# A change to a kernel

A Trainium2 kernel in raw Bass. Each change is traced through the code before it is run; then its result is given, and at the end why.

## The inputs

From the reference program:

~~~python
D_MODEL = 1024
BATCH = 1
SEQ = 512
DEPTH = 1
HG_HEADS = 8
HG_DK = 128
HG_DV = 128
HG_CHUNK = 64
RET_HEADS = 4
RET_DK = 256
RET_DV = 512
RET_CHUNK = 128
ROPE_BASE = 10000.0
PEER_HEADS = 8
PEER_NKEYS = 128
PEER_N_EXPERTS = PEER_NKEYS * PEER_NKEYS
PEER_QDIM = 256
PEER_HALF = PEER_QDIM // 2
PEER_TOPK = 16
PEER_BLOCK = 128
NORM_EPS = 1e-6
IN_SIZES = (HG_HEADS * HG_DK, HG_HEADS * HG_DK, HG_HEADS * HG_DV, HG_HEADS * HG_DV,
            RET_HEADS * RET_DK, RET_HEADS * RET_DK, RET_HEADS * RET_DV, RET_HEADS * RET_DV,
            D_MODEL, D_MODEL)
IN_WIDTH = (2 * HG_HEADS * HG_DK + 2 * HG_HEADS * HG_DV + 2 * RET_HEADS * RET_DK
            + 2 * RET_HEADS * RET_DV + 2 * D_MODEL)
CHUNK = 64
Q_BLOCK = 128
MIX = D_MODEL
W_LRU = MIX // 2
LRU_BLOCKS = 8
LRU_BW = W_LRU // LRU_BLOCKS
LRU_C = 8.0
CONV_A = 4
SB_HEADS = 4
SB_DH = MIX // 4 // SB_HEADS
SB_W = SB_HEADS * SB_DH
DF_HEADS = 4
DF_DV = MIX // 4 // DF_HEADS
DF_DQK = DF_DV // 2
CONV_FF = 3
def setup_inputs(seed=0):
    out = dict(first_inputs(seed))
    for name, value in second_inputs(seed + 1).items():
        if name != "x":
            out[name + "_2"] = value
    return out
def setup_inputs(seed=0):
    import zlib
    import numpy as np
    out = dict(_drawn_inputs(seed))
    spreads = {}
    factors = {'hg_norm_w': 3.133,
     'norm1_g_2': 3.236,
     'conv_a_b_2': 8.264,
     'b_rgate_2': 35.489,
     'b_igate_2': 33.208,
     'lam_k1_2': 8.0,
     'subln_g_2': 28.252,
     'norm2_g_2': 11.278,
     'conv_ff_b_2': 23.251,
     'final_g_2': 22.973}
    for name, (base, spread) in spreads.items():
        noise = np.random.default_rng([zlib.crc32(name.encode()), seed]).standard_normal(out[name].shape)
        drawn = base * np.exp(spread * noise) if base else spread * noise
        out[name] = __import__('jax').numpy.asarray(drawn.astype(out[name].dtype))
    for name, factor in factors.items():
        out[name] = (out[name] * factor).astype(out[name].dtype)
    return out
~~~

## The kernel

This version passes the check below. Parts that the changes do not touch are left out, as marked.

~~~python
import numpy as np
import concourse.bass as bass
from concourse import mybir
F32 = mybir.dt.float32
F32R = mybir.dt.float32r
U32 = mybir.dt.uint32
ACT = mybir.ActivationFunctionType
ALU = mybir.AluOpType
AX = mybir.AxisListType
P = 128
D = 1024
T = 512
KT = D // P
TT = T // P
DB = TT - 1
DT = DB * P
EPS = 1e-6
HG_HEADS, HG_DK = 8, 128
RET_HEADS, RET_DK, RET_DV = 4, 256, 512
PEER_HEADS, TOPK, NKEYS = 8, 16, 128
CHOICES = PEER_HEADS * TOPK
FULL_ROWS, SHORT = 4, 4
CANDS = FULL_ROWS * TOPK + (TOPK - FULL_ROWS) * SHORT
GROUP = 32
CHOICE_TILES = 30
MERGE_PARTS = 16
SHARES_AT = 7
PART = CHOICES // MERGE_PARTS
KEY_SLOTS = 4
UNITS = NKEYS // 2
AHEAD = 4
# ... lines 32 to 37 stand in the diff
CHUNKS = CHOICES // CHUNK
HELD_ROWS = 4
LRU_TILES = 4
SB_HEADS, SB_DH = 4, 64
DF_HEADS, DF_DV, DF_DQK = 4, 64, 32
FF = 2816
FF_TILES = FF // P
PLAIN_BANK = (0, 1, 5, 6, 0, 1)
UP_RING = (0, 1, 5, 6)
LAM_INIT = 0.8 - 0.6 * float(np.exp(-0.3 * 0))
LEVELS = [0, 64, 32, 16, 8, 4, 2, 1]
VEC = {}
_at = 0
for _name, _n in (("norm_mix", 8), ("bounds", 16), ("hg_norm", 8), ("norm_ffn", 8), ("final", 8),
                  ("norm1", 8), ("conv_a_w", 16), ("conv_a_b", 4), ("b_r", 4), ("b_i", 4), ("lam", 4),
                  ("subln", 1), ("norm2", 8), ("conv_ff_w", 3 * 2 * FF_TILES), ("conv_ff_b", 2 * FF_TILES),
                  ("final2", 8), ("lam_qk", 128)):
    VEC[_name] = (_at, _n)
    _at += _n
N_VEC = _at
TAB = {}
_at = 0
for _name, _n in (("identity", 128), ("later", 128), ("earlier", 128), ("halves", 128), ("iota16", 16), ("iota128", 128),
                  ("cos", 512), ("sin", 512), ("decay", RET_HEADS * 512), ("scan_keep", 512), ("distance", 512), ("levels", 8 * 128)):
    TAB[_name] = (_at, _n)
    _at += _n
N_TAB = _at
STREAM = (("hf", 8), ("hq", 8), ("hi", 8), ("rqk", 16), ("rv", 16), ("gates", 16), ("hg", 8), ("w_hg", 8),
          ("rg", 16), ("w_ret", 16), ("w_out", 8), ("peer_q", 16), ("experts", 256),
          ("in_2", 12), ("values_2", 4), ("late_2", 4), ("out_2", 8), ("up", 44), ("down", 22))
N_STREAM = sum(n for _, n in STREAM)
RAW = 4
FIRST_SUMS = 5
DENSE_BANK = ((2, 3, 0), (5, 6, 7))
def sums_of_unit(u):
    n = UNITS - 1 - FIRST_SUMS
    return range(max(u - FIRST_SUMS, 0) * CHOICES // n, min(max(u + 1 - FIRST_SUMS, 0) * CHOICES // n, CHOICES))
class Count:
    def __init__(self, eng, passed):
        self.eng, self.passed, self.base, self.loops = eng, passed, {}, []
    def alone(self):
        if self.loops:
            self.eng.sem_inc(self.passed, 1)
    def due(self, sem, n=1, back=0):
        self.base[sem.name] = self.base.get(sem.name, 0) + n
        value = least = self.base[sem.name] - back
        for reg, deltas, first in self.loops:
            step = deltas.get(sem.name, 0)
            if step:
                value = value + reg * step
                least += step * first
        assert least >= 0 or isinstance(value, int), sem.name
        return max(value, 0) if isinstance(value, int) else value
    def once(self, body, *args):
        before = dict(self.base)
        body(*args)
        self.delta = {s: v - before.get(s, 0) for s, v in self.base.items() if v != before.get(s, 0)}
    def loop(self, first, end, body):
        start, delta = dict(self.base), self.delta
        self.alone()
        self.base = {s: v - first * delta.get(s, 0) for s, v in start.items()}
        with self.eng.Fori(first, end) as i:
            self.loops.append((i, delta, first))
            body(i)
            self.loops.pop()
        self.base = {s: v + (end - first) * delta.get(s, 0) for s, v in start.items()}
    def repeat(self, n, body):
        self.once(body, 0)
        if n > 1:
            self.loop(1, n, body)
def build(nc, x, weights, vectors, tables, keys, lru_gates, out):
    top = nc.sbuf_base + (-nc.sbuf_base) % 64
    limit = nc.sbuf_usable_end
    def place(name, shape, at, dtype=F32):
        size = int(np.prod(shape[1:])) * 4
        assert top + at + size <= limit, (name, top + at + size, limit)
        return nc.alloc_sbuf_tensor_at(name, shape, dtype, offset=top + at)
    KB = 1024
    w_raw = place("w_raw", [P, RAW, 1024], 0)
    w_hi = place("w_hi", [P, 2, 1024], 16 * KB, F32R)
# ... lines 118 to 180 left out
    pick = place("pick", [P, CHOICES, TOPK], SMALL + 2 * KB)
    S1 = A0 + 96 * KB
    top_s = place("top_s", [P, 16, TOPK], S1)
    top_u = place("top_u", [P, 16, TOPK], S1 + KB, U32)
    best_s = place("best_s", [P, PEER_HEADS, TOPK], S1 + 3 * KB)
# ... lines 186 to 190 left out
    gate_at = place("gate_row_of_choice", [P, DB, CHOICES], S1 + 8 * KB, U32)
    gate_of = place("gate_of_choice", [P, DB, CHOICES], S1 + 10 * KB)
# ... lines 193 to 203 left out
    dense = place("dense_sums", [P, DB, 1024], A0 + 44 * KB)
# ... lines 205 to 263 left out
    gates_added = [sem(f"gates_added{n}") for n in range(DB)]
# ... lines 265 to 303 left out
    weighted, ew_ready, x_added, lam_by_dve = (sem(n) for n in (
        "weighted", "ew_ready", "x_added", "lam_by_dve"))
# ... lines 306 to 348 left out
    def _(sp):
# ... lines 350 to 363 left out
        copies = iter([(g, half, pair) for g in range(NKEYS // GROUP) for half in range(2) for pair in range(GROUP // 2)])
        def copy_values():
            g, half, pair = next(copies)
            tile = weights[START["experts"] + g * (2 * GROUP) + GROUP + half * (GROUP // 2) + pair, :, :]
            key = g * GROUP + 2 * pair
            sp.dma_start(values[key:key + 2, :, half, :].rearrange("e p n -> p e n"),
# ... lines 370 to 377 left out
        for n, tile in enumerate(early):
            load(tile, n % RAW)
            if COPY_FROM <= n < COPY_FROM + NKEYS:
                copy_values()
            clear = n - CLEAR_FROM
            if clear == 0:
                sp.wait_ge(consts_set, 3)
            if 0 <= clear < CLEARS:
                some = NKEYS // CLEARS
                sp.dma_start(gates[clear * some:clear * some + some, :, :].rearrange("e k t -> k e t"),
                             zeros[:].unsqueeze(1).to_broadcast((P, some, DT))).then_inc(gates_cleared, 16)
        def first_layer(g):
            def four(i):
                for s in range(RAW):
                    load(g * (2 * GROUP) + (i * RAW + (START["experts"] + s)), s)
            c.repeat(GROUP // RAW, four)
        c.repeat(NKEYS // GROUP, first_layer)
        def load_unit(g, i, u, first):
            sp.wait_ge(weighted, c.due(weighted, 2, back=2 * AHEAD))
            for e in range(2):
                key, slot = i * (2 * AHEAD) + (g * GROUP + 2 * u + e), 2 * u + e
                sp.dma_start(act_in[:, slot, :], acts[bass.ds(key, 1), :, 0:DT].rearrange("a p n -> (a p) n")).then_inc(key_in[u], 16)
                sp.dma_start(g_in[:, slot, :], gates[bass.ds(key, 1), :, :].rearrange("a k t -> (a k) t")).then_inc(key_in[u], 16)
            if first and u >= AHEAD // 2:
                sp.wait_ge(tile_done, VALUES)
            sp.wait_ge(split_done, c.due(split_done, 2, back=RAW if first and u < AHEAD // 2 else 2 * AHEAD))
            for half in range(2):
                tile = i * AHEAD + (START["experts"] + g * (2 * GROUP) + GROUP + half * (GROUP // 2) + u)
                sp.dma_start(raw_slot(2 * u + half), weights[bass.ds(tile, 1), :, :].rearrange("a p n -> (a p) n")).then_inc(raw_loaded[u], 16)
        for n in range(DB):
            sp.wait_ge(gates_added[n], 16 * CHOICES)
        for g in range(NKEYS // GROUP):
            for p in range(2):
                sp.wait_ge(act_spilled[p], c.due(act_spilled[p], 16 * GROUP // 2))
            def units(i, first=False):
                for u in range(AHEAD):
                    load_unit(g, i, u, first)
            c.once(units, 0, g == 0)
            c.loop(1, GROUP // (2 * AHEAD), units)
        load_run(START["in_2"], 4)
        load_run(START["in_2"] + 8, 4)
        load_run(START["values_2"], 4)
        load_run(START["in_2"] + 4, 4)
        load_run(START["late_2"], 4)
        rest = N_STREAM - START["out_2"]
        load_run(START["out_2"], rest - rest % RAW)
        for s in range(rest % RAW):
            load(N_STREAM - rest % RAW + s, s)
        def store(first, end):
            sp.dma_start(out[:, first:end, :], final[:, first:end, :]).then_inc(out_done, 16)
        sp.wait_ge(final_done, 2)
        store(0, 2)
        sp.wait_ge(last_by_pool, KT // 2 + 2)
        store(5, 7)
        sp.wait_ge(final_done, 4)
        store(2, 4)
        sp.wait_ge(last_by_pool, KT // 2 + 3)
        store(7, 8)
        sp.wait_ge(final_done, 5)
        store(4, 5)
        sp.wait_ge(out_done, 16 * 5)
    @block.gpsimd
    def _(pool):
        c = Count(pool, pool_passed)
        one_col = ones[:, 0:1]
        pool.wait_ge(consts_set, 2)
        def split(slot, held=2):
            pair = slot % 2
            pool.wait_ge(raw_loaded[slot], c.due(raw_loaded[slot], 16))
            pool.wait_ge(tile_done, c.due(tile_done, 1, back=held))
            nc.gpsimd.tensor_tensor(w_hi[:, pair, :], w_raw[:, slot, :], one_col.to_broadcast((P, 1024)), ALU.mult).then_inc(hi_split, 1)
            pool.wait_ge(hi_split, c.due(hi_split))
            nc.gpsimd.tensor_tensor(w_lo[:, pair, :], w_raw[:, slot, :], f32(w_hi[:, pair, :]), ALU.subtract).then_inc(split_done, 1)
            pool.wait_ge(split_done, c.due(split_done))
        def four(i):
            for s in range(RAW):
                split(s)
        c.repeat(START["experts"] // RAW, four)
        gate_words = gates.rearrange("e k (t one) -> (e k t) one", one=1)
        def add_gates(n):
            for j in range(CHOICES):
                if j % PART == 0:
# ... lines 460 to 465 stand in the diff
        pool.wait_ge(gates_cleared, 16 * CLEARS)
        for n in range(DB):
            add_gates(n)
        value_rows = values.rearrange("e p half n -> (e p) (half n)")
        act_words = acts.rearrange("e p (t one) -> (e p t) one", one=1)
        def fetch_rows(j):
            if j >= ROW_SLOTS:
                pool.wait_ge(row_summed, j - j % 2 - ROW_SLOTS + 2)
            pool.indirect_dma_start(
                out=row_slot[j % ROW_SLOTS][:], out_offset=None, in_=value_rows,
                in_offset=bass.IndirectOffsetOnAxis(ap=v_row[:, j:j + 1], axis=0)).then_inc(v_row_in[j // 2 % PAIR_SLOTS], 16)
        def fetch_acts(n):
            if n > 1:
                pool.wait_ge(rows_ready, DB * MERGE_PARTS + 1 + (n - 1))
            for j in range(n * CHUNK, n * CHUNK + CHUNK):
                pool.indirect_dma_start(
                    out=row_act[:, j:j + 1], out_offset=None, in_=act_words,
                    in_offset=bass.IndirectOffsetOnAxis(ap=act_row[:, j:j + 1], axis=0)).then_inc(row_act_in[n % 2], 16)
        pool.wait_ge(rows_ready, DB * MERGE_PARTS + 1)
        pool.wait_ge(values_copied, 16 * NKEYS)
        for j in range(HELD_ROWS):
            fetch_rows(j)
        for p in range(2):
            pool.wait_ge(act_spilled[p], 16 * NKEYS // 2)
        fetch_acts(0)
        for j in range(HELD_ROWS, CHUNK):
            fetch_rows(j)
        for n in range(1, CHUNKS):
            fetch_acts(n)
            for j in range(n * CHUNK, n * CHUNK + CHUNK):
                fetch_rows(j)
        for s in range(RAW):
            c.due(raw_loaded[s], 16 * 2 * NKEYS // RAW)
        c.due(tile_done, 2 * NKEYS)
        tile = START["experts"] + 2 * NKEYS
        pool.wait_ge(split_done, c.due(split_done, 2 * NKEYS))
        c.repeat((START["out_2"] - tile) // RAW, four)
        def held_split(p):
            slot = 2 + p
            hi, lo = w_held[p]
            pool.wait_ge(raw_loaded[slot], c.due(raw_loaded[slot], 16))
            c.due(tile_done)
            if p == 0:
                pool.wait_ge(sb_z_done, TT * SB_HEADS)
                pool.wait_ge(df_p_ready, TT * 3 + 2)
            else:
                pool.wait_ge(df_s_done, TT * DF_HEADS)
                pool.wait_ge(sb_w_ready, SB_HEADS)
            nc.gpsimd.tensor_tensor(hi[:], w_raw[:, slot, :], one_col.to_broadcast((P, 1024)), ALU.mult).then_inc(hi_split, 1)
            pool.wait_ge(hi_split, c.due(hi_split))
            nc.gpsimd.tensor_tensor(lo[:], w_raw[:, slot, :], f32(hi[:]), ALU.subtract).then_inc(split_done, 1)
            pool.wait_ge(split_done, c.due(split_done))
        pool.wait_ge(sb_sp_ready, 3)
        split(0)
        pool.wait_ge(df_s_done, TT * 3 + 3)
        split(1)
        held_split(0)
        held_split(1)
        split(0, 4)
        split(1, 4)
        split(2)
        split(3)
        c.repeat((N_STREAM - START["up"]) // RAW, four)
        for s in range((N_STREAM - START["up"]) % RAW):
            split(s)
        for j in range(0, KT, 2):
            pool.wait_ge(last_by_act, j + 2)
            nc.gpsimd.tensor_tensor(last_sq[:, j, :], last_sq[:, j, :], last_sq[:, j + 1, :], ALU.add).then_inc(last_by_pool, 1)
        pool.wait_ge(rstd_f_ready, 2)
        for k in range(5, KT):
            pool.wait_ge(last_by_act, KT + k + 1)
            nc.gpsimd.tensor_tensor(final[:, k, :], resid[:, k, :], rstd[:], ALU.mult).then_inc(last_by_pool, 1)
    @block.tensor
    def _(pe):
        c = Count(pe, pe_passed)
        mm = nc.tensor.matmul
        def settle():
            pe.wait_ge(acc_read_act, c.due(acc_read_act, 0))
            pe.wait_ge(acc_read_dve, c.due(acc_read_dve, 0))
            pe.wait_ge(tok_read, c.due(tok_read, 0))
# ... lines 546 to 549 left out
        def tile_fm(p, rhs_hi, rhs_lo, acc, first=True, last=True):
            pe.wait_ge(split_done, c.due(split_done))
            for k in range(KT):
                col = slice(k * P, (k + 1) * P)
                ins = three(acc, w_hi[:, p, col], w_lo[:, p, col], rhs_hi[:, k, :], rhs_lo[:, k, :],
# ... lines 555 to 565 left out
        def first_plain(acc, in_banks):
# ... lines 567 to 570 left out
            for k in range(KT):
                col = slice(k * P, (k + 1) * P)
                pe.wait_ge(plain_hi, c.due(plain_hi))
                mm(acc, w_hi[:, 0, col], h_hi[:, k, :], start=k == 0, stop=False)
                mm(acc, w_lo[:, 0, col], h_hi[:, k, :], start=False, stop=False)
# ... lines 576 to 579 left out
        def last_plain(p, acc):
            pe.wait_ge(split_done, c.due(split_done))
            for k in range(KT):
                col = slice(k * P, (k + 1) * P)
                ins = three(acc, w_hi[:, p, col], w_lo[:, p, col], h_hi[:, k, :], h_lo[:, k, :], k == 0, k == KT - 1)
# ... lines 585 to 587 left out
        def first_normed(p, acc):
            pe.wait_ge(split_done, c.due(split_done))
            for k in range(KT):
                col = slice(k * P, (k + 1) * P)
                pe.wait_ge(h_ready, c.due(h_ready))
                ins = three(acc, w_hi[:, p, col], w_lo[:, p, col], h_hi[:, k, :], h_lo[:, k, :], k == 0, k == KT - 1)
# ... lines 594 to 597 left out
        def plain_fm(plain, sum_after, in_banks=False):
            before = c.due(plain_read, plain) - plain
            for u in range(plain):
# ... lines 601 to 605 left out
                elif u < plain - 1:
# ... lines 607 to 628 left out
        def group_tm(between=None, at=2, fresh=False, between_at=2):
            for j in range(4):
# ... lines 631 to 633 left out
                for k2 in range(2):
                    k = 2 * j + k2
                    col = slice(k2 * 512, k2 * 512 + 512)
                    for tt in range(TT):
                        tok = slice(tt * P, tt * P + P)
# ... lines 639 to 641 left out
                        mm(o, h_hi[:, k, tok], w_hi[:, j % 2, col], start=k == 0, stop=False)
                        mm(o, h_hi[:, k, tok], w_lo[:, j % 2, col], start=False, stop=False)
                        ins = mm(o, h_lo[:, k, tok], w_hi[:, j % 2, col], start=False, stop=k == KT - 1)
# ... lines 645 to 655 left out
        def tile_part(p, acc, part):
# ... lines 657 to 659 left out
            for k in (2 * part, 2 * part + 1):
                col = slice(k * P, (k + 1) * P)
                ins = three(acc, w_hi[:, p, col], w_lo[:, p, col], h_hi[:, k, :], h_lo[:, k, :], k == 0, k == KT - 1)
            if part == 3:
                ins.then_inc(tile_done, 1)
        def hgrn_head(i, p, after_level):
            def level(lhs, rhs, l):
                pe.wait_ge(lev_read, c.due(lev_read, 1, back=2))
                for j in range(TT):
                    tok = slice(j * P, j * P + P)
                    if l == 0:
                        ins = mm(bank[2][:, tok], lhs[:, tok], rhs[:, tok], start=j == 0, stop=j == TT - 1)
                    else:
                        w = LEVELS[l]
                        right = rhs[:, tok].rearrange("p (b n) -> p b n", n=2 * w)[:, :, w:2 * w]
                        ins = mm(bank[2 + l % 2][:, j * (P // 2):(j + 1) * (P // 2)], lhs[:, tok], right, start=j == 0, stop=j == TT - 1)
# ... lines 676 to 726 left out
            for m in range(4):
                pe.wait_ge(ret_o_read, c.due(ret_o_read, 1, back=2))
                for j in range(TT):
                    ins = mm(bank[4 + m % 2][:, j * P:T], rvh[:, j, m * P:m * P + P], ratt[:, j * 512:j * 512 + T - j * P],
                             start=j == 0, stop=j == TT - 1)
                ins.then_inc(ret_o_done, 1)
            for m in range(4):
                if m == 2:
                    tiles_fm(2, h_hi, h_lo, acc_read_act)
                pe.wait_ge(sq_done, c.due(sq_done))
                mm(bank[6][:], ones[:], sq[:, m % 2, :], start=m == 0, stop=m == 3).then_inc(sq_used, 1)
        c.repeat(RET_HEADS, ret_head)
        pe.wait_ge(ret_o_read, c.due(ret_o_read, 0))
        dense_fm(24, h_hi, h_lo, gated)
        for n in range(2):
            pe.wait_ge(gated, c.due(gated, 0, back=1 - n))
            tile_fm(n, oh_hi, oh_lo, bank[n][:])
        c.due(acc_read_dve, 2)
        tiles_fm(6, oh_hi, oh_lo, acc_read_dve)
        def ret_tile(half, acc):
            pe.wait_ge(split_done, c.due(split_done))
            for k in range(KT):
                col = slice(k * P, (k + 1) * P)
                ins = three(acc, w_hi[:, half, col], w_lo[:, half, col], or_hi[:, k % TT, 2 * half + k // TT, :], or_lo[:, half * KT + k, :],
                            half == 0 and k == 0, half == 1 and k == KT - 1)
            ins.then_inc(tile_done, 1)
        def two_deep(i):
            for n in range(2):
                pe.wait_ge(merged, c.due(merged, 1, back=2))
                for half in range(2):
                    ret_tile(half, bank[n][:])
        for n in range(2):
            pe.wait_ge(acc_read_dve, c.due(acc_read_dve, 0, back=1 - n))
            c.due(merged, 1)
            for half in range(2):
                ret_tile(half, bank[n][:])
        c.repeat(3, two_deep)
        settle()
        for n in range(KT):
            pe.wait_ge(acc_read_dve, c.due(acc_read_dve, 1, back=2))
            if n:
                tile_fm(n % 2, m_hi, m_lo, bank[n % 2][:])
            else:
                pe.wait_ge(split_done, c.due(split_done))
                pe.wait_ge(merged, c.due(merged, 0, back=1))
                for k in range(KT):
                    if k == KT - 1:
                        pe.wait_ge(merged, c.due(merged, 0))
                    col = slice(k * P, (k + 1) * P)
                    ins = three(bank[0][:], w_hi[:, 0, col], w_lo[:, 0, col], m_hi[:, k, :], m_lo[:, k, :], k == 0, k == KT - 1)
                ins.then_inc(tile_done, 1)
        pe.wait_ge(acc_read_dve, c.due(acc_read_dve, 0, back=1))
        fresh_fm(16, 4, 0, acc_read_act)
        settle()
        pe.wait_ge(masks_keys_lru_in, 48)
        for tt in range(TT):
            pe.wait_ge(score_read, c.due(score_read, 4, back=8))
            for n in range(16):
                ins = mm(score_bank(tt, n // 4)[:, n % 4 * P:n % 4 * P + P], peer_q[:, n, tt * P:tt * P + P], sub_keys[:, n, :],
                         start=n % 4 == 0, stop=n % 4 == 3)
            ins.then_inc(score_done, 1)
        pe.wait_ge(score_read, c.due(score_read, 0, back=4))
        def first_layer(i):
            for n in range(RAW):
                hi, lo = value_slot(n)
                pe.wait_ge(acc_read_act, c.due(acc_read_act, 1, back=2))
                pe.wait_ge(split_done, c.due(split_done))
                for k in range(KT):
                    col = slice(k * P, (k + 1) * P)
                    ins = three(bank[n % 2][:], hi[:, col], lo[:, col], h_hi[:, k, :], h_lo[:, k, :], k == 0, k == KT - 1)
                ins.then_inc(tile_done, 1)
        c.repeat(NKEYS // RAW, first_layer)
        pe.wait_ge(score_read, c.due(score_read, 0))
        pe.wait_ge(rows_ready, DB * MERGE_PARTS + 1)
        pe.wait_ge(acc_read_act, c.due(acc_read_act, 0, back=1))
        def turn_sums(k):
            return nc.tensor.transpose(bank[k][:, DT:T], summed[:, k * P:k * P + P], t_("identity"))
        def second_layer(first, last):
            for q in range(2):
                for half in range(2):
# ... lines 807 to 818 stand in the diff
                                ins.then_inc(dense_summed, 1)
                    if not (ends and half == 1):
                        ins.then_inc(tile_done, 1)
        def turn_dense():
            pe.wait_ge(acc_read_act, c.due(acc_read_act, 0))
            pe.wait_ge(row_summed, CHOICES)
            pe.wait_ge(dense_by_dve, DB)
            for k in range(KT):
                if k == 4:
                    pe.wait_ge(dense_by_act, DB)
                for tt in range(DB):
                    ins = nc.tensor.transpose(bank[k][:, tt * P:tt * P + P], dense[:, tt, k * P:k * P + P], t_("identity"))
                    if k == tt == 0:
                        ins.then_inc(tile_done, 1)
                turn_sums(k).then_inc(bank_summed, 1)
        n = NKEYS // 4
        c.once(second_layer, True, False)
        c.loop(1, n - 1, lambda i: second_layer(False, False))
        c.once(second_layer, False, True)
        turn_dense()
        fresh_fm(8, 6, 2, acc_read_act, late_sum=lambda: sum_up(1, 6), in_banks=True)
        pe.wait_ge(masks_keys_lru_in, 64)
        def lru_gate(n):
            if n < 2:
                pe.wait_ge(conv_done, 4 * n + 4)
            else:
                pe.wait_ge(lru_scanned, n - 1)
            gate_r, gate_i = recurrence_bank(n)
            mm(gate_r[:], lru_w[:, n, :], lru_y[n][:], start=True, stop=True)
            mm(gate_i[:], lru_w[:, 4 + n, :], lru_y[n][:], start=True, stop=True).then_inc(lru_gate_done, 1)
        group_tm(lambda: [lru_gate(n) for n in range(2)], between_at=1)
        for n in range(2, LRU_TILES):
            lru_gate(n)
        LATE = ACT_READ["late_2"]
        def head_row(h):
            return slice(64 * (h % 2), 64 * (h % 2) + 64)
        def sb_logits(h, j):
            row = head_row(h)
            if j > 1:
                pe.wait_ge(sb_z_read, TT * h + j - 1)
            elif h > 1:
                pe.wait_ge(sb_tail_read, TT * (h - 1) + j - 1)
            elif h:
                pe.wait_ge(lru_scanned, LRU_TILES)
            else:
                pe.wait_ge(tok_read, c.due(tok_read, 0, back=TT - 1 - j))
            mm(first_logits_bank(h, j)[:, 0:T - j * P], in2[row, 10 + h // 2, j * P:j * P + P], in2[row, 8 + h // 2, j * P:T],
               start=True, stop=True).then_inc(sb_z_done, 1)
        def sb_tails(h, j):
            pe.wait_ge(sb_sp_ready, h + 1)
            if j > 1:
                pe.wait_ge(sb_tail_read, TT * h + j - 1)
            elif h + 1 < SB_HEADS:
                pe.wait_ge(sb_z_read, TT * (h + 1) + j + 3)
            else:
                pe.wait_ge(sb_tail_read, TT * h + j - 1)
            acc = bank[j % 2]
            for j2 in range(j, TT):
                ins = mm(acc[:, (j2 - j) * P:T - j * P], t_("later") if j2 == j else ones[:], sbw[h][:, j2, 0:T - j2 * P],
                         start=j2 == j, stop=j2 == TT - 1)
            ins.then_inc(sb_tail_done, 1)
        def sb_out(h):
            pe.wait_ge(sb_w_ready, h + 1)
            if h == 2:
                pe.wait_ge(sb_o_read, 1)
            for j in range(TT):
                ins = mm(bank[6][head_row(h), j * P:T], val2[:, j, h * 64:h * 64 + 64], sbw[h][:, j, 0:T - j * P],
                         start=j == 0, stop=j == TT - 1)
            ins.then_inc(sb_o_done, 1)
        def df_logits(h, i):
            if h or i:
                pe.wait_ge(df_s_read, TT * h + i)
            else:
                pe.wait_ge(sb_z_read, TT)
            for q in range(2):
                r0 = 64 * (h % 2) + 32 * q
                ins = mm(bank[2 + q][:, 0:(i + 1) * P], in2[r0:r0 + 32, 12 + h // 2, i * P:i * P + P],
                         in2[r0:r0 + 32, 14 + h // 2, 0:(i + 1) * P], start=True, stop=True)
            ins.then_inc(df_s_done, 1)
        def df_turn(h, i):
# ... lines 899 to 921 left out
        def df_spread(pair):
# ... lines 923 to 925 left out
            for half in range(2):
                for j in range(TT):
                    ins = mm(bank[DF_SPREAD_BANK[pair]][head_row(half), j * P:j * P + P],
                             df_rs[:, pair, 2 * j + half:2 * j + half + 1].to_broadcast((P, 64)), t_("identity"), start=j == 0, stop=j == TT - 1)
            ins.then_inc(df_spread_done, 1)
        def late_part(n, parts):
            acc = bank[4 if n == 1 else 5]
            for part in parts:
# ... lines 934 to 939 left out
                for k in (2 * part, 2 * part + 1):
                    col = slice(k * P, (k + 1) * P)
                    ins = three(acc[:], w_hi[:, n % 2, col], w_lo[:, n % 2, col], h_hi[:, k, :], h_lo[:, k, :],
# ... lines 943 to 1010 left out
        def out_part(n, k, first=False):
# ... lines 1012 to 1019 left out
            col = slice(k * P, (k + 1) * P)
            return three(acc[:], hi[:, col], lo[:, col], mix_hi[:, k, :], mix_lo[:, k, :], first, k == KT - 1)
# ... lines 1022 to 1097 left out
        pe.wait_ge(acc_read_dve, c.due(acc_read_dve, 0, back=1))
# ... lines 1099 to 1112 left out
        pe.wait_ge(ff_ready, c.due(ff_ready, 0, back=1))
        pe.wait_ge(acc_read_act, c.due(acc_read_act, 0))
        pe.wait_ge(acc_read_dve, c.due(acc_read_dve, 0, back=2))
        def down(i, first, last):
            for p in range(2):
                pe.wait_ge(split_done, c.due(split_done))
                for n in (0, 1, 2, 3, 4, 7, 5, 6) if first else range(KT):
                    if first and p == 0 and n in (5, 6):
                        pe.wait_ge(acc_read_dve, c.due(acc_read_dve, 0, back=6 - n))
                    col = slice(n * P, n * P + P)
                    ins = three(bank[n][:], w_hi[:, p, col], w_lo[:, p, col], one(ff_hi, i * 2 + p), one(ff_lo, i * 2 + p),
# ... lines 1124 to 1137 left out
    def _(act):
# ... lines 1139 to 1254 left out
        for tt in range(TT):
# ... lines 1256 to 1354 left out
        for tt in range(TT):
# ... lines 1356 to 1369 left out
        for key in range(NKEYS - 2):
            if key + 3 < NKEYS:
                tile_hi(key + 3)
            key_act(key, key % 2)
            if key % CHOICE_TILES == SHARES_AT and key // CHOICE_TILES < TT:
# ... lines 1375 to 1380 left out
        def key_hi(key):
            act.wait_ge(weighted, key + 1)
            fn(ew_hi[:, key % KEY_SLOTS, 0:DT], expert_w[:, key % KEY_SLOTS, :], ACT.Copy).then_inc(ew_hi_ready, 1)
# ... lines 1384 to 1400 left out
        for tt in range(DB):
# ... lines 1402 to 1430 left out
        act.wait_ge(plain_read, c.due(plain_read, 6, back=2))
# ... lines 1432 to 1606 left out
    def _(dve):
# ... lines 1608 to 1929 left out
        def keys_by_half(tt):
            return bank[6 + tt % 2][:, 0:16 * TOPK].rearrange("p (h two r) -> p two h r", two=2, r=TOPK)
        def places_of(tt):
            return bank[6 + tt % 2][:, 16 * TOPK:16 * TOPK + 2 * CHOICES].rearrange("p (a n) -> p a n", n=CHOICES)
        def choose_halves(tt, first, end):
# ... lines 1935 to 1941 left out
            ve.tensor_copy(bank[6 + tt % 2][:, 0:16 * TOPK].rearrange("p (n r) -> p n r", r=TOPK), top_u[:]).then_inc(dve_step, 1)
            by_half = top_s[:].rearrange("p (h two) r -> p two h r", two=2)
            n = FULL_ROWS * TOPK
            for first, rows, width, part in ((0, FULL_ROWS, TOPK, cand[:, :, 0:n]), (FULL_ROWS, TOPK - FULL_ROWS, SHORT, cand[:, :, n:CANDS])):
# ... lines 1946 to 1949 left out
        def choose(first=0, end=PEER_HEADS):
            best16([(cand[:, h, :], best_s[:, h, :], best_u[:, h * TOPK:h * TOPK + TOPK]) for h in range(first, end)])
# ... lines 1952 to 1954 left out
            for n, (op, amount) in enumerate(((ALU.logical_shift_right, 4), (ALU.bitwise_and, TOPK - 1),
# ... lines 1956 to 1958 left out
            tt_(best_s[:], best_s[:], denom[:, 0, :].unsqueeze(2).to_broadcast((P, PEER_HEADS, TOPK)), ALU.subtract).then_inc(best_shifted, 1)
        def places(tt):
# ... lines 1961 to 1964 left out
            ts(place_f[:, 2, :], place_f[:, 2, :], -(FULL_ROWS * TOPK // SHORT - FULL_ROWS), None, ALU.add).then_inc(dve_step, 1)
# ... lines 1966 to 1972 left out
        def pick_keys(tt, n):
            p3 = pick[:]
            p4 = pick[:].rearrange("p (h k) r -> p h k r", k=TOPK)
            tt_(p3, places_of(tt)[:, n, :].unsqueeze(2).to_broadcast((P, CHOICES, TOPK)),
                t_("iota16").unsqueeze(1).to_broadcast((P, CHOICES, TOPK)), ALU.is_equal).then_inc(dve_step, 1)
            dve.wait_ge(dve_step, c.due(dve_step))
            tt_(p4, p4, keys_by_half(tt)[:, n].unsqueeze(2).to_broadcast((P, PEER_HEADS, TOPK, TOPK)), ALU.mult).then_inc(dve_step, 1)
# ... lines 1980 to 1983 left out
        def chosen_gates(tt):
# ... lines 1985 to 1989 left out
            tt_(chosen[:, 3, :].rearrange("p (h k) -> p h k", k=TOPK), best_s[:],
                denom[:, 1, :].unsqueeze(2).to_broadcast((P, PEER_HEADS, TOPK)), ALU.mult).then_inc(dve_step, 1)
# ... lines 1992 to 1997 left out
        def place_rows(tt):
# ... lines 1999 to 2001 left out
            if tt == DB:
# ... lines 2003 to 2006 left out
            ts(low_f[:], low_f[:], float(DT if tt < DB else T), tiny[:, 44:45], ALU.mult, ALU.add).then_inc(dve_step, 1)
            dve.wait_ge(dve_step, c.due(dve_step))
            if tt == DB:
# ... lines 2010 to 2013 left out
        def merge_equal(tt, part):
            n = CHOICES // MERGE_PARTS
            big, own = (P, n, CHOICES), slice(part * n, part * n + n)
            pairs = pick[:, 0:n * CHOICES // TOPK, :].rearrange("p a b -> p (a b)").rearrange("p (j k) -> p j k", k=CHOICES)
# ... lines 2018 to 2027 left out
        def choices(tt, part):
            if part in (0, 1, 3, 4):
                choose_halves(tt, *{0: (0, 5), 1: (5, 9), 3: (9, 14), 4: (14, 16)}[part])
            elif part == 5:
                choose(0, PEER_HEADS // 2)
            elif part == 6:
                choose(PEER_HEADS // 2)
            elif part == 8:
                places(tt)
            elif part == 9:
                pick_keys(tt, 0)
            elif part == 10:
                picked(0)
                pick_keys(tt, 1)
            elif part == 12:
                picked(1)
                chosen_gates(tt)
            elif part == 13:
                place_rows(tt)
            elif part > 13 and tt < DB:
# ... lines 2048 to 2058 left out
        def weigh_key(key):
            s, u = key % (2 * AHEAD), key // 2
            if key >= KEY_SLOTS:
                dve.wait_ge(ew_ready, key - KEY_SLOTS + 1)
            dve.wait_ge(key_in[u % AHEAD], 64 * (u // AHEAD + 1))
            tt_(expert_w[:, key % KEY_SLOTS, :], act_in[:, s, :], g_in[:, s, :], ALU.mult).then_inc(weighted, 1)
        def key_lo(key):
            s = key % KEY_SLOTS
            dve.wait_ge(weighted, key + 1)
            dve.wait_ge(ew_hi_ready, key + 1)
            tt_(ew_lo[:, s, 0:DT], expert_w[:, s, :], f32(ew_hi[:, s, 0:DT]), ALU.subtract).then_inc(ew_ready, 1)
# ... lines 2070 to 2073 left out
        def add_row(j):
            chunk, rows = j // CHUNK, row_slot[j % ROW_SLOTS]
            if j % CHUNK == 0:
                col = slice(j, j + CHUNK)
                dve.wait_ge(row_act_in[chunk % 2], 16 * CHUNK * (chunk // 2 + 1))
                tt_(row_w[:, col], row_act[:, col], chosen[:, 3, col], ALU.mult).then_inc(rows_ready, 1)
                dve.wait_ge(rows_ready, DB * MERGE_PARTS + 1 + (chunk + 1))
# ... lines 2081 to 2086 left out
        def unit(u):
# ... lines 2088 to 2096 left out
            for key in range(2 * u + 2, min(2 * u + 4, NKEYS)):
                weigh_key(key)
            if len(sums) > 1:
                add_row(sums[-1])
        for key in range(2):
            weigh_key(key)
        for key in range(2):
            key_lo(key)
        for key in range(2, 4):
            weigh_key(key)
# ... lines 2107 to 2118 left out
        for tt in range(DB):
# ... lines 2120 to 2255 left out
        for h in range(SB_HEADS):
# ... lines 2257 to 2278 left out
            elif h == 2:
# ... lines 2280 to 2343 left out
        dve.wait_ge(tile_done, c.due(tile_done, FF_TILES, back=1))
# ... lines 2345 to 2357 left out
def tables_of_shapes():
# ... lines 2359 to 2372 left out
    half = RET_DK // 2
    inv = f(10000.0) ** (-np.arange(half, dtype=f) / f(half))
# ... lines 2375 to 2429 left out
        np.broadcast_to(lam_qk, (P, 128))], axis=1)
# ... lines 2431 to 2451 left out
~~~

## The check

Each version is built for the chip and then run in the instruction-level simulator with its race detector on. The run must end, and the outputs must be finite and agree with the reference within bounds. A version can fail by a data race, a semaphore race, a deadlock, NaN or inf, wrong values, a read of memory that it has not written, or a refusal by the build. The simulator fills memory that was never written with NaN and refuses most reads of bytes that still belong to an earlier tile.

## Change 1, to the kernel above

~~~diff
--- before.py
+++ after.py
@@ -32,6 +32,7 @@
 COPY_FROM = 8
 CLEARS = 64
 CLEAR_FROM = 10
+FLIGHT = 4
 PAIR_SLOTS = 4
 ROW_SLOTS = 2 * PAIR_SLOTS
 CHUNK = 8
@@ -460,6 +461,8 @@
                     pool.wait_ge(rows_ready, n * MERGE_PARTS + j // PART + 1)
                 if j and j % TOPK == 0:
                     pool.wait_ge(gates_added[n], 16 * j)
+                elif j % TOPK > FLIGHT:
+                    pool.wait_ge(gates_added[n], 16 * (j - FLIGHT))
                 pool.indirect_dma_start(
                     out=gate_words, out_offset=bass.IndirectOffsetOnAxis(ap=gate_at[:, n, j:j + 1], axis=0),
                     in_=gate_of[:, n, j:j + 1], in_offset=None).then_inc(gates_added[n], 16)
@@ -807,12 +810,12 @@
                     pe.wait_ge(split_done, c.due(split_done))
                     hi, lo = value_slot(q * 2 + half)
                     ends = last and q == 1
-                    for e in range(2):
-                        if half == 0:
-                            pe.wait_ge(ew_ready, c.due(ew_ready))
-                        key, col = q * 2 + e, slice(e * 512, e * 512 + 512)
-                        for tt in range(DB):
-                            tok = slice(tt * P, tt * P + P)
+                    if half == 0:
+                        pe.wait_ge(ew_ready, c.due(ew_ready, 2))
+                    for tt in range(DB):
+                        tok = slice(tt * P, tt * P + P)
+                        for e in range(2):
+                            key, col = q * 2 + e, slice(e * 512, e * 512 + 512)
                             ins = three(bank[DENSE_BANK[half][tt]][:], ew_hi[:, key, tok], ew_lo[:, key, tok], hi[:, col], lo[:, col],
                                         first and q == 0 and e == 0, ends and e == 1)
                             if ends and half == e == 1:
~~~

### Trace

1. The diff, hunk by hunk.
 - Hunk 1 adds the Python constant `FLIGHT = 4`. No buffer is touched.
 - Hunk 2, in `add_gates(n)` on the Pool queue, adds `elif j % TOPK > FLIGHT: pool.wait_ge(gates_added[n], 16 * (j - FLIGHT))` before the indirect scatter of column `j` of `gate_of` into `gate_words`. The semaphore is `gates_added[n]`.
 - Hunk 3, in `second_layer` on TensorE, merges two `ew_ready` waits of 1 into one of 2 and swaps the loops so that `tt` is outer and `e` inner. The banks are `DENSE_BANK = ((2, 3, 0), (5, 6, 7))`. The semaphores are `ew_ready`, `dense_summed` and `tile_done`.

2. Hunk 1, name clash. `FLIGHT` is an integer that no other printed line uses. No space total moves. Closed.

3. Hunk 2, can the new wait hang? `TOPK` is 16 and `CHOICES` is 128.
 - j=0 has no gates wait. j=1..4 give `j % 16` of 1..4, so no wait either.
 - j=5 waits for 16 after five DMAs are issued (possible total 80). j=6 waits for 32 of 96. j=15 waits for 176 of 240.
 - j=16 takes the first branch and waits for 256 of 256. j=21 waits for 272 of 336. j=127 waits for 1968 of 2032.
 Each threshold lies below what is already issued, and no issued DMA depends on Pool passing the wait. No deadlock.

4. Hunk 2, what can meet the wait? The increment is `.then_inc(gates_added[n], 16)` on every scatter, all on one semaphore. At j=5, scatters 0 to 4 can all be in flight, since nothing was waited between them except `rows_ready` at `j % PART == 0` (`PART` is 8), which does not concern their completion. The threshold is 16. Does scatter 0, and only scatter 0, meet it? The Trainium skill's DMA page, on why a DMA increments by 16, says that a DMA's share of the count comes from up to 16 engines that finish independently. It also says that two DMAs in flight on one semaphore can fill each other's count. It asks for one semaphore per in-flight slot. So 16 can be reached by a mix of increments from scatters 0 to 4. The question stays open for the detector.

5. Does anything else order those increments?
 - Shared queue: all the scatters are issued from Pool. The same skill page, under "Two DMAs through the same engine are not ordered", says that a shared queue does not order completions and that nothing orders DMAs across the 16 engines.
 - Old first branch: at j=16 it asks for 256, exactly the sum of all issued increments, so one set alone can meet it. That form was unambiguous.
 - New waits: at j=20 there is none (20 % 16 = 4). At j=21 the threshold is 272, and 256 is already certain. The remaining 16 can come from any of scatters 16 to 20.
 - Middle trip j=72: 72 % 16 = 8, so the threshold is 16*68=1088. Issued is 72*16=1152. Certain from the drain at j=64 is 1024. The missing 64 can come from any four of scatters 64 to 71, as far as ordering is known.
 The wait can be met by different increments.

6. Does the rest of the kernel use such partial waits?
 - `row_act_in[n % 2]` is waited at `16 * CHUNK * (chunk // 2 + 1)`. For n > 1, `fetch_acts` waits on `rows_ready` for chunk n-2, so the count is a whole total for that semaphore.
 - `key_in[u]` is waited at 64 per round, four DMAs of 16. Its refill waits on `weighted`.
 - `raw_loaded` is one semaphore per slot.
 - `masks_keys_lru_in` is waited at 48 and later at 64. Whether the fourth load is gated behind the third is on left-out lines.
 The printed waits stand on whole totals of what may be in flight, and the new wait does not.

7. Does the new wait guard data? It only limits the number in flight. The final readers on SP wait `gates_added[n]` at `16 * CHOICES` = 2048, the full sum, so they see every scatter. `gate_of` and `gate_at` still wait on `rows_ready` as before. So no wrong gate value follows. The exposure is only the ambiguous wait itself.

8. Hunk 3, `ew_ready`. Per q the old code took `due` 1 twice, now `due` 2 once: 2, 4 in the first call, then +4 per call. Totals agree, so the later base is unchanged. Can waiting for both keys before any matmul block? DVE increments in `key_lo(key)` after `weighted` and `ew_hi_ready`. Act's `key_hi` waits are partly left out, but the release PE gives is `tile_done`, raised once per half after both `e`, in both versions. No increment was ever sent between e=0 and e=1 of one q except the final `dense_summed`. So key 2q+1 never depended on the e=0 matmuls. No hang.

9. Hunk 3, accumulation. For bank `DENSE_BANK[half][tt]` the order remains e=0 then e=1. The start flag holds at first, q=0, e=0: banks 2, 3, 0 for half 0 and 5, 6, 7 for half 1, once each, in different banks. Two groups never share a bank, so no `first_mm` clears another's bits. The stop flag holds at `ends and e == 1`. The sums are equal in the same per-bank order.

10. Hunk 3, evacuation. Last call, q=1, half=1: the increments now come after (tt0,e1), (tt1,e1), (tt2,e1), still three. When `dense_summed` reaches 1, banks 2 and 5 are complete. PE goes on to banks 6 and 7, having done half 0 earlier, so a reader of banks 2 or 5 meets no PE write. At 2, banks 3 and 6 are complete and only 7 remains. `ins` for `tile_done` is the tt=2, e=1 matmul, the last issued, and the skill's TensorE page has matmuls completing in program order. Closed.

11. First use of bank 0: `acc_read_act` with `back=1` covers all earlier layers except the last, which used bank 1. Banks 5 to 7 follow `score_read` with due 0, and banks 6 and 7 also the `rows_ready` wait after it. The swap alters only when bank 0 comes within the half, and those waits precede all of it.

12. Weighing. The matmul swap keeps counts, banks and sums. The scatter window puts a threshold inside the range of up to eleven in-flight scatters on one semaphore, starting at n=0, j=5, before the second layer runs. It is a fault of ordering on every schedule, although the data would come out right. The remaining doubt is whether the detector treats Pool's own queue as ordered. The forecast is a semaphore race on `gates_added[0]` at j=5.

Verdict before the run: it fails with a semaphore race (chance of passing: 24 in 100).

### Result

The version failed with a semaphore race.

~~~text
SemaphoreRace: Pool (I-1918) waits for semaphore $135 gates_added0 >= 16, which can be met by Pool (I-1903) (incremented it to 16) and also by Pool (I-1915) (incremented it to 80): on hardware the wait may pass after either.
~~~

## Trying a fix

Steps 4 and 5 found this fault: the message's wait for 16 on `gates_added0` is step 4's wait at j=5, and its increments to 16 and 80 are those of scatters 0 and 4. A repair needs thresholds equal to everything issued; a full wait every `FLIGHT` scatters supplies that and still bounds the flight.

~~~diff
--- before.py
+++ after.py
@@ -460,8 +460,6 @@
                 if j % PART == 0:
                     pool.wait_ge(rows_ready, n * MERGE_PARTS + j // PART + 1)
-                if j and j % TOPK == 0:
+                if j and j % FLIGHT == 0:
                     pool.wait_ge(gates_added[n], 16 * j)
-                elif j % TOPK > FLIGHT:
-                    pool.wait_ge(gates_added[n], 16 * (j - FLIGHT))
                 pool.indirect_dma_start(
                     out=gate_words, out_offset=bass.IndirectOffsetOnAxis(ap=gate_at[:, n, j:j + 1], axis=0),
~~~

At j=4, 8, up to 124, the threshold `16 * j` is the sum of all increments issued so far, so only the full set meets it, and later increments are ordered after the wait. At most four scatters of one `n` are in flight. The final total stays 2048 and no semaphore is added. The remaining risk is a second fault in the swapped matmul loops, whose counts and bank order agree on the printed lines; a pass is likely. Chance of passing: 88 in 100.

The patched version passed the check.

The pass confirms that full waits remove the ambiguity; the patched version was not run on a chip. The patch removes every ambiguous wait on `gates_added[n]`, and `FLIGHT` still bounds the scatters of one `n`. It gives up the sliding window, since every fourth scatter now waits for a full drain. "A repair needs thresholds equal to everything issued" is too strict: one semaphore per in-flight slot would also do. The swapped matmul loops were not tested alone.

## Why change 1 failed

A wait for a count is sound when any increment that it leaves out is ordered after the wait, or after the increments it counted. At j=5 the wait for 16 leaves out 64 of the 80 issued, and nothing orders the increments of scatters 1 to 4 after those of scatter 0. Before change 1, the drains at multiples of `TOPK` asked for everything issued, so they left out only increments ordered after the wait.

On a chip the early pass is real, but nothing printed relies on it. The wait only limits scatters in flight. The version before change 1 let up to 16 scatters of one `n` fly without it, the drains at multiples of 16 remain, and SP waits for the full `16 * CHOICES` = 2048 before reading `gates`. So only the checker objects (chip not run).

The trace in hindsight. The forecast was right, by the real cause. Steps 4 and 5 decided it.

Step 12 is false in "up to eleven in-flight scatters": at j=15, scatters 0 to 14 have been issued with no drain between them, and partial increments can meet the earlier waits, so up to fifteen may be unfinished. Step 8 is false in "except the final `dense_summed`": that increment needs `half == e == 1`, so in the old order none fell between e=0 and e=1. Step 8 is also false in "raised once per half after both `e`": `if not (ends and half == 1)` skips the last half, whose `tile_done` comes from `turn_dense`. Step 6 is false in "one semaphore per slot": in `load_unit`, `raw_loaded[u]` counts the loads of the two slots `raw_slot(2 * u + half)`. Step 6 is also too broad in "The printed waits stand on whole totals": for the first group SP waits for `act_spilled[p]` at `16 * GROUP // 2` = 256 of the 1024 that Pool later waits for, and what orders the later spills is on left-out lines. Step 5 is too narrow in "any four of scatters 64 to 71": the missing 64 can be made of partial increments from all eight. Step 11 is too narrow in naming bank 0 alone: the swap also moves matmuls of banks 2, 3, 5, 6 and 7 within their halves. Step 3 is false in "Each threshold lies below what is already issued": at j=16 the threshold equals the 256 issued, which cannot hang either.

The result settles the doubt whether Pool's queue counts as ordered: for the completions of these DMAs it does not. Steps 8, 10 and 11 rest partly on left-out Act and DVE lines. The patched version leaves the matmul reordering in place and passes, so the simulator found no fault there.

To carry over. When a change adds a throttle wait on DMAs that share one semaphore, compare its threshold with the total of increments already issued. If it is smaller, yet above what earlier waits already guarantee, and the increments left out are not ordered after the counted ones, different completions can meet it, even on a single issuing queue.
